# A change to a kernel

A Trainium2 kernel in raw Bass. Each change is traced through the code before it is run; then its result is given, and at the end why.

## The inputs

From the reference program:

~~~python
D_MODEL = 1024
BATCH = 1
SEQ = 1024
DEPTH = 1
CHUNK = 64
RNN_WIDTH = 1024
RNN_HEADS = 8
RNN_HEAD_DIM = RNN_WIDTH // RNN_HEADS
CONV_WIDTH = 4
LRU_C = 8.0
SGU_WIDTH = 1024
SGU_GROUPS = 8
SGU_GROUP_DIM = SGU_WIDTH // SGU_GROUPS
SGU_BLOCK = 2 * CHUNK
D_FF = 3 * D_MODEL
FFN_CONV_WIDTH = 3
N_BRANCHES = 2
N_MOD = 6
EPS = 1e-6
IN_COLS = 2 * RNN_WIDTH + 2 * SGU_WIDTH + N_BRANCHES * D_MODEL
kernel_name = "hybrid_rglru_sgu_convffn_block"
_drawn_inputs = setup_inputs
def setup_inputs(seed: int = 0) -> dict:
    key = jax.random.key(seed)
    ks = jax.random.split(key, 26)
    def nrm(k, shape, scale):
        return jax.random.normal(k, shape, jnp.float32) * scale
    a_c = jax.random.uniform(ks[12], (DEPTH, RNN_WIDTH), jnp.float32, 0.9, 0.999)
    s = a_c ** (1.0 / LRU_C)
    lru_lambda = jnp.log(s) - jnp.log1p(-s)
    return {
        "x": nrm(ks[0], (BATCH, SEQ, D_MODEL), 1.0),
        "c": nrm(ks[1], (BATCH, D_MODEL), 1.0),
        "w_ada": nrm(ks[2], (DEPTH, D_MODEL, N_MOD * D_MODEL), D_MODEL ** -0.5),
        "b_ada": nrm(ks[3], (DEPTH, N_MOD * D_MODEL), 0.02),
        "norm_mix_g": 1.0 + nrm(ks[4], (DEPTH, D_MODEL), 0.05),
        "w_in": nrm(ks[5], (DEPTH, D_MODEL, IN_COLS), D_MODEL ** -0.5),
        "rnn_conv_w": nrm(ks[6], (DEPTH, CONV_WIDTH, RNN_WIDTH), CONV_WIDTH ** -0.5),
        "rnn_conv_b": nrm(ks[7], (DEPTH, RNN_WIDTH), 0.02),
        "lru_w_a": nrm(ks[8], (DEPTH, RNN_HEADS, RNN_HEAD_DIM, RNN_HEAD_DIM), RNN_HEAD_DIM ** -0.5),
        "lru_b_a": nrm(ks[9], (DEPTH, RNN_WIDTH), 0.02),
        "lru_w_x": nrm(ks[10], (DEPTH, RNN_HEADS, RNN_HEAD_DIM, RNN_HEAD_DIM), RNN_HEAD_DIM ** -0.5),
        "lru_b_x": nrm(ks[11], (DEPTH, RNN_WIDTH), 0.02),
        "lru_lambda": lru_lambda,
        "sgu_ln_g": 1.0 + nrm(ks[13], (DEPTH, SGU_WIDTH), 0.05),
        "sgu_ln_b": nrm(ks[14], (DEPTH, SGU_WIDTH), 0.02),
        "sgu_w_s": nrm(ks[15], (DEPTH, SGU_GROUPS, SGU_BLOCK, SGU_BLOCK), SGU_BLOCK ** -0.5),
        "sgu_b_s": 1.0 + nrm(ks[16], (DEPTH, SGU_GROUPS, SGU_BLOCK), 0.1),
        "w_branch_a": nrm(ks[17], (DEPTH, RNN_WIDTH, D_MODEL), RNN_WIDTH ** -0.5),
        "w_branch_b": nrm(ks[18], (DEPTH, SGU_WIDTH, D_MODEL), SGU_WIDTH ** -0.5),
        "w_out": nrm(ks[19], (DEPTH, D_MODEL, D_MODEL), D_MODEL ** -0.5),
        "norm_ffn_g": 1.0 + nrm(ks[20], (DEPTH, D_MODEL), 0.05),
        "w_up": nrm(ks[21], (DEPTH, D_MODEL, 2 * D_FF), D_MODEL ** -0.5),
        "ffn_conv_w": nrm(ks[22], (DEPTH, FFN_CONV_WIDTH, 2 * D_FF), FFN_CONV_WIDTH ** -0.5),
        "ffn_conv_b": nrm(ks[23], (DEPTH, 2 * D_FF), 0.02),
        "w_down": nrm(ks[24], (DEPTH, D_FF, D_MODEL), D_FF ** -0.5),
        "norm_final_g": 1.0 + nrm(ks[25], (D_MODEL,), 0.05),
    }
def setup_inputs(seed=0):
    import zlib
    import numpy as np
    out = dict(_drawn_inputs(seed))
    spreads = {}
    factors = {'lru_b_a': 38.301,
     'lru_b_x': 8.0,
     'sgu_ln_g': 6.996,
     'sgu_ln_b': 28.588,
     'ffn_conv_b': 6.072,
     'rnn_conv_b': 3.577,
     'sgu_b_s': 3.564,
     'norm_ffn_g': 2.725}
    for name, (base, spread) in spreads.items():
        noise = np.random.default_rng([zlib.crc32(name.encode()), seed]).standard_normal(out[name].shape)
        drawn = base * np.exp(spread * noise) if base else spread * noise
        out[name] = __import__('jax').numpy.asarray(drawn.astype(out[name].dtype))
    for name, factor in factors.items():
        out[name] = (out[name] * factor).astype(out[name].dtype)
    return out
~~~

## The kernel

This version passes the check below. Parts that the changes do not touch are left out, as marked.

~~~python
from contextlib import ExitStack
import concourse.bass as bass
from concourse import mybir
F32 = mybir.dt.float32
F32R = mybir.dt.float32r
ALU = mybir.AluOpType
ACT = mybir.ActivationFunctionType
AX = mybir.AxisListType.X
P = 128
HALF = 512
EPS = 1e-6
LRU_C = 8.0
def build(nc, a, out):
    _, S, D = a["x"].shape
    KT = D // P
# ... lines 16 to 31 left out
    for t, rows in enumerate(ROWS):
# ... lines 33 to 54 left out
    with ExitStack() as ctx:
        def sem(name):
            return ctx.enter_context(nc.semaphore(name))
        BASE = (nc.sbuf_base + 31) // 32 * 32
        KB = 1024
        TILE = 4 * S
        OFF = {}
        at = BASE
        for name, size in (("H", 8 * 2 * TILE), ("Y", 8 * 2 * TILE), ("X", 8 * TILE),
                           ("WRAW", 2 * TILE), ("WSP", 4 * TILE), ("T", 4 * TILE), ("BD", 3 * KB),
                           ("C", 4 * KB + 512)):
# ... lines 66 to 69 left out
        def place(name, shape, dt, region, offset=0):
            return nc.alloc_sbuf_tensor_at(name, [P] + shape, dt, offset=OFF[region] + offset)
        QUAD = 8 * HALF * 4
        KH = KT // 2
        HALF_OP = KH * P * 4
        def quad(name, region, offset):
            return place(name, [2, KH, HALF], F32R, region, offset)
        yq = place("yq", [4, 2, KH, HALF], F32R, "Y")
# ... lines 78 to 80 left out
        t1w, t2w = (place(n, [KH, HALF], F32, "H", i * QUAD + QUAD // 2) for i, n in enumerate(("t1w", "t2w")))
        hq = place("hq", [4, 2, KH, HALF], F32R, "MY")
# ... lines 83 to 85 left out
        v1w, v2w, v3w = (place(n, [KH, HALF], F32, "MH", i * QUAD + QUAD // 2) for i, n in enumerate(("v1w", "v2w", "v3w")))
        raw = [place(f"raw{i}", [KH, P], F32, r, o) for i, (r, o) in enumerate(
            [("WRAW", i * HALF_OP) for i in range(4)] + [("T", 0), ("T", HALF_OP)])]
        wop = [place(f"wop{i}", [2, KH, P], F32R, "WSP", 2 * i * HALF_OP) for i in range(4)]
        snap_p1 = place("snap_p1", [HALF], F32, "T", 3 * TILE)
        snap_p5 = place("snap_p5", [HALF], F32, "T", 3 * TILE + 4 * HALF)
        snap_u2 = place("snap_u2", [HALF], F32, "BD")
        snap_u2r = place("snap_u2r", [HALF], F32, "T", 2 * TILE)
        xtok = place("xtok", [NB, D], F32, "Y")
        ada_w = [place(f"ada_w{i}", [KT, HALF], F32, r, o * QUAD) for i, (r, o) in enumerate(
            [("H", 0), ("Y", 3), ("H", 1), ("Y", 2)])]
        x0T = place("x0T", [KT, S], F32, "H", 2 * QUAD)
        tn = place("tn", [KT, S], F32, "X")
# ... lines 99 to 105 stand in the diff
        xc_split = place("xc_split", [2, S], F32R, "X")
        xc = [place(f"xc{i}", [S], F32, "X", (3 - i) * TILE) for i in range(2)]
        gg = [place(f"gg{i}", [S], F32, "X", (4 + i) * TILE) for i in range(2)]
        th, m2 = (place(n, [S], F32, "X", (6 + i) * TILE) for i, n in enumerate(("th", "m2")))
        la_a = place("la_a", [S], F32, "H", 3 * QUAD)
        ti = [place(f"ti{i}", [S], F32, "H", 3 * QUAD + (1 + i) * TILE) for i in range(2)]
# ... lines 112 to 114 left out
        tg = [place(f"tg{i}", [S], F32, "T", (1 + i) * TILE) for i in range(2)]
        ws_raw = place("ws_raw", [G, P], F32, "T", 1 * TILE)
        sbias = place("sbias", [G, P], F32, "H", 3 * QUAD + TILE)
        vhat = place("vhat", [G, P], F32, "H", 3 * QUAD + 2 * TILE)
        wsT = place("wsT", [G, P], F32, "H", 3 * QUAD + 3 * TILE)
        YA_AT = {"b11": ("H", 3), "b22": ("Y", 0), "t1": ("H", 0), "t2": ("H", 1), "t3": ("H", 2), "b21": ("Y", 2), "t4": ("Y", 1)}
        ya_quad = {part: quad(f"ya_{part}", r, o * QUAD) for part, (r, o) in YA_AT.items()}
        ya_raw = {part: place(f"ya_raw_{part}", [KH, HALF], F32, r, o * QUAD + QUAD // 2) for part, (r, o) in YA_AT.items()}
        ya_pair = [place("ya_pair0", [2, S], F32, "T", TILE), place("ya_pair1", [3, S], F32, "H", 3 * QUAD)[:, 0:3:2, :]]
        ma = place("ma", [KH, S], F32, "Y", 3 * QUAD)
        yb_split = [place(f"yb_split{k}", [2, S], F32R, "H", ((3 + k // 2) % 4) * QUAD + k % 2 * 2 * TILE) for k in range(KT)]
        merged_split = place("merged_split", [KT, 2, S], F32R, "MH")
        xT = place("xT", [KT, S], F32, "X")
        mt = place("mt", [S], F32, "T", 3 * TILE)
        to1q, to2q, to3q, to4q = (quad(f"to{i + 1}q", "MY", at * QUAD) for i, at in enumerate((3, 0, 1, 2)))
        to2_last = place("to2_last", [HALF], F32, "T", 3 * TILE)
        snap_o1, snap_o5 = (place(n, [HALF], F32, "T", TILE + i * 4 * HALF) for i, n in enumerate(("snap_o1", "snap_o5")))
        sq_o = place("sq_o", [S], F32, "T", 2 * TILE)
        ada_ring = [place(f"ada_ring{i}", [D], F32, "Y", QUAD + at * TILE) for i, at in enumerate((0, 1, 3))]
        ada_acc = place("ada_acc", [D], F32, "Y", QUAD + 2 * TILE)
        QC = 2 * P
        quarter_ring = [place(f"quarter_ring{i}", [QC], F32, "H", 3 * QUAD + i * 4 * QC) for i in range(4)]
        quarter_acc = place("quarter_acc", [QC], F32, "BD", 2 * KB)
        n22, n12 = (place(n, [KH, HALF], F32, "MH", (i + 1) * QUAD) for i, n in enumerate(("n22", "n12")))
        HID_AT = [("MH", 3 * QUAD), ("MH", 3 * QUAD + QUAD // 2), ("T", TILE), ("MH", 0)]
        hid = [place(f"hid{i}", [2, S], F32R, r, o) for i, (r, o) in enumerate(HID_AT)]
        hidw = [place(f"hidw{i}", [2, S], F32, r, o) for i, (r, o) in enumerate(HID_AT)]
        part_b = [place(f"part_b{i}", [2, HALF], F32R, r, o) for i, (r, o) in enumerate(HID_AT)]
        part_t = [place(f"part_t{i}", [2, HALF], F32R, r, o) for i, (r, o) in enumerate(HID_AT)]
        raw_t = [place(f"raw_t{i}", [2, HALF], F32, r, o) for i, (r, o) in enumerate(HID_AT)]
        part_3 = [place(f"part_3{i}", [2, HALF], F32R, r, o + TILE) for i, (r, o) in enumerate(HID_AT)]
        DK = 2
        D_SIZE = 2 * DK * HALF * 4
# ... lines 148 to 150 left out
        dq = [place(f"dq{i}", [2, DK, HALF], F32, r, o * D_SIZE) for i, (r, o) in enumerate(D_AT)]
        q = place("q", [S], F32, "T", 3 * TILE)
        sq = place("sq", [S], F32, "MY", 3 * QUAD)
        diag = place("diag", [NB, P], F32, "MY", 3 * QUAD + TILE)
        n11_rows, n21 = place("n11_rows", [KH, S], F32, "MH", 3 * QUAD), place("n21", [KH, HALF], F32, "T", TILE)
        n11 = n11_rows[:, :, 0:HALF]
        qf = place("qf", [S], F32, "MH", QUAD)
        sqf = [place(f"sqf{i}", [HALF], F32, "MH", QUAD + TILE + i * 4 * HALF) for i in range(4)]
        fin = place("fin", [KT, S], F32, "MY")
        otok = place("otok", [NB, D], F32, "MY", 8 * TILE)
        coff = [0]
        def const(name, shape, dt=F32):
# ... lines 163 to 165 left out
            t = place(name, shape, dt, "C", coff[0])
# ... lines 167 to 169 left out
        ident = const("ident", [P])
        ones = const("ones", [P])
        mod = const("mod", [6 * KT])
# ... lines 173 to 175 left out
        cact = const("cact", [KT])
        hba = const("hba", [KT])
        hbx = const("hbx", [KT])
        la4 = const("la4", [KT])
        la4n = const("la4n", [KT])
        lt = const("lt", [6, KT])
# ... lines 182 to 189 left out
        dsh = const("dsh", [KH])
        assert coff[0] <= 4 * KB + 512, coff[0]
        def C(name, i=0, n=1):
            c0 = col[name] + i
# ... lines 194 to 202 stand in the diff
            return t[:, :, :].rearrange("p h (b t) -> p (h b) t", t=P)
        consts_made, eps_made, param_T, param_col = sem("consts_made"), sem("eps_made"), sem("param_T"), sem("param_col")
        x_landed = [sem(f"x_landed{i}") for i in range(4)]
        rows_landed = [sem(f"rows_landed{i}") for i in range(2)]
        ada_landed = [[sem(f"ada_landed{p}_{i}") for i in range(2)] for p in range(4)]
# ... lines 208 to 215 stand in the diff
        raw_land = [sem(f"raw_land{i}") for i in range(6)]
        s_made, snapped, joined = sem("s_made"), sem("snapped"), sem("joined")
        bd_landed, bd_hi, bd_lo, bd_done = (sem(x) for x in ("bd_landed", "bd_hi", "bd_lo", "bd_done"))
        tap0, conv_done, xc_hi, xc_lo = (sem(x) for x in ("tap0", "conv_done", "xc_hi", "xc_lo"))
        gelu_done, gates_read, ach, th_ready, w1_ready = (sem(x) for x in ("gelu_done", "gates_read", "scalar_step", "th_ready", "w1_ready"))
        m2_ready, msq_ready, tail_step, scanned, y_ready = (sem(x) for x in ("m2_ready", "msq_ready", "tail_step", "scanned", "y_ready"))
        ya_spilled = [sem(f"ya_spilled{i}") for i in range(2)]
        tg_ready, tg_spilled, tg_back = sem("tg_ready"), [sem(f"tg_spilled{i}") for i in range(2)], [sem(f"tg_back{i}") for i in range(2)]
        zv_ready, ws_landed, ws_masked, ws_psum, ws_ready = (sem(x) for x in ("zv_ready", "ws_landed", "ws_masked", "ws_psum", "ws_ready"))
        r_psum, sbias_ready = sem("r_psum"), sem("sbias_ready")
        v_psum, var_ready, sd_ready, vhat_ready, mix_psum, mixed_ready, zu_ready, yb_ready = (
            sem(x) for x in ("v_psum", "var_ready", "sd_ready", "vhat_ready", "mix_psum", "mixed_ready",
                             "zu_ready", "yb_ready"))
        kept_back, ya_hi, ya_lo = [sem(f"kept_back{i}") for i in range(2)], sem("ya_hi"), sem("ya_lo")
        yb_hi, yb_lo, ma_done, mb_done, mg_hi, mg_lo = (
            sem(x) for x in ("yb_hi", "yb_lo", "ma_done", "mb_done", "mg_hi", "mg_lo"))
        ring_landed, ring_used = [sem(f"ring_landed{s}") for s in range(4)], sem("ring_used")
        ada_sum, ada_psum, mod_ready = (
            sem(x) for x in ("ada_sum", "ada_psum", "mod_ready"))
        x2_ready, sq2_ready, q2_added = (sem(x) for x in ("x2_ready", "sq2_ready", "q2_added"))
        x2_half, sq2_half, q2_half = sem("x2_half"), sem("sq2_half"), sem("q2_half")
        half_done = sem("half_done")
        ss_ready, ss_root, diag_ready, rbc_ready, nt_ready = (
            sem(x) for x in ("ss_ready", "ss_root", "diag_ready", "rbc_ready", "nt_ready"))
        dsh_ready, t_made = sem("dsh_ready"), sem("t_made")
        tap0ab, taps_done = sem("tap0ab"), sem("taps_done")
        ga_ready, g_ready, hid_hi, hid_lo = (sem(x) for x in ("ga_ready", "g_ready", "hid_hi", "hid_lo"))
        part_raw, part_hi, part_lo = sem("part_raw"), sem("part_hi"), sem("part_lo")
        part_out = [sem(f"part_{n}_out") for n in ("b", "t", "3")]
        block_landed = [sem(f"block_landed{i}") for i in range(7)]
        tile_done, down_used, fin_ready, sqf_ready, qf_added = (
            sem(x) for x in ("tile_done", "down_used", "fin_ready", "sqf_ready", "qf_added"))
        o_psum, o_act, o_dve, stored = (sem(x) for x in ("o_psum", "o_act", "o_dve", "stored"))
        H = [slice(h * HALF, (h + 1) * HALF) for h in range(2)]
# ... lines 250 to 345 left out
        def prev_unit(pos, kind, back=1):
# ... lines 347 to 376 left out
        def _(sp):
            def cols(w, c):
                return w[:, :, c:c + P]
            def load_rows(t):
                for name, n in ROWS[t]:
                    c0 = col[name] - t * P
                    sp.dma_start(prow[c0:c0 + n, t, :], row_src[name]).then_inc(rows_landed[min(t, 1)], 16)
            def load_x(i):
                sp.dma_start(xtok[:, 2 * i:2 * i + 2, :], x_tok[:, 2 * i:2 * i + 2, :]).then_inc(x_landed[i], 16)
            def load_modulation(p):
                c0 = (D if p in SCALE_PARTS else 0) + p // 2 * HALF
                for i, k in enumerate((slice(0, KH), slice(KH, KT))):
                    sp.dma_start(ada_w[p][:, k, :], w_ada[:, k, c0:c0 + HALF]).then_inc(ada_landed[p][i], 16)
            def weights(pos, start=0, stop=4):
                kind, u = item = SEQ[pos]
                for name, slot, freed_by in loads[item][start:stop]:
# ... lines 393 to 402 left out
                    else:
                        row, half = int(name[1]) - 1, int(name[2]) - 1
                        w, c0 = {"R": (w_in, row * D + u * P), "ZU": (w_in, 2 * D + (2 * u + row) * P),
# ... lines 406 to 611 left out
        @block.gpsimd
        def _(pool):
            nc.gpsimd.memset(ident[:, :], 0.0).then_inc(consts_made, 1)
            pool.wait_ge(consts_made, 1)
# ... lines 616 to 621 stand in the diff
                a11, a21, a22, a12, s1 = (raw[at[x][0]][:, 0:depth[n0], :] for x in ("A11", "A21", "A22", "A12", "S1"))
                if 0 in parts:
                    if at["S1"][1] is not None:
                        pool.wait_ge(f_lo, at["S1"][1] + 1)
# ... lines 626 to 664 left out
        def _(pe):
            PRODUCTS = ((0, 0), (0, 1), (1, 0))
            def token_sums(psum, h, q=q):
                for j in range(HB):
                    last = nc.tensor.matmul(psum[:, j:j + 1], q[:, h * HALF + j * P:h * HALF + (j + 1) * P],
                                            ones[:, 0:1], start=True, stop=True)
                last.then_inc(ss_ready, 1)
            def norm_scale(h):
                pe.wait_ge(diag_ready, h + 1)
                nc.tensor.matmul(ps[3][:, h, :], ones[:, :],
# ... lines 675 to 679 left out
            def param_columns(t):
                n = sum(n for _, n in ROWS[t])
                return nc.tensor.transpose(ps[0][:, min(t, 1), t * P:t * P + n], prow[0:n, t, :], ident[0:n, 0:n])
            for i in range(NB):
# ... lines 684 to 687 left out
                for m in range(KT):
                    last = nc.tensor.transpose(blocks(ps[XSLOT[i % 3]])[:, m, :], xtok[:, i, m * P:(m + 1) * P], ident[:, :])
                last.then_inc(xT_psum, 1)
# ... lines 691 to 694 left out
            for t in range(1, len(ROWS)):
                last = param_columns(t)
            last.then_inc(param_T, 1)
            pe.wait_ge(cact_ready, 1)
            def column_sums(acc, n, psum):
# ... lines 700 to 744 stand in the diff
                if pos < 2:
                    return
                pe.wait_ge(*outputs_read(pos - 2, tile))
                now = pos - 1
# ... lines 749 to 759 left out
            def three(bank, left, lk, right, rk, first, last, onto=False):
                for w, x in PRODUCTS:
                    done = nc.tensor.matmul(bank, left[:, w, lk, :], right[:, x, rk, :],
                                            start=(first and w == 0 and x == 0), stop=(last and w == 1),
                                            skip_group_check=onto)
                return done
            def product7(bank, n, right, onto=False, row_ready=None):
                ready(n)
                for k in range(depth[n]):
                    if row_ready is not None and k in row_ready:
                        pe.wait_ge(*row_ready[k])
# ... lines 771 to 836 left out
            def normed(k, x, h):
                return BLOCKS[k // KH][h][:, x, k % KH, :]
            FIRST = BANKS[0] + BANKS[1]
            def first_gates():
# ... lines 841 to 870 left out
                pe.wait_ge(s1_ready, 2)
                part_columns(3)
                pe.wait_ge(shift_ready, 2)
# ... lines 874 to 879 left out
            def block_diag(m, banks):
# ... lines 881 to 883 left out
                for j in range(2):
                    for w, x in PRODUCTS:
                        for h in range(2):
                            last = nc.tensor.matmul(banks[j][:, h, :], bd_split[:, w, j, :], xc_split[:, x, H[h]],
                                                    start=(w == 0 and x == 0), stop=(w == 1))
                    last.then_inc(bd_done, 1)
            def between(pos, w):
# ... lines 891 to 894 left out
                if SEQ[pos] == ("ZV", 1) and w == 2:
                    pe.wait_ge(*outputs_read(pos - 1, 0))
                    pe.wait_ge(ws_masked, 1)
                    for g in range(G):
                        last = nc.tensor.transpose(blocks(past[0])[:, g, :], ws_raw[:, g, :], ident[:, :])
                    last.then_inc(ws_psum, 1)
                if SEQ[pos] == ("ZV", 2) and w == 2:
                    pe.wait_ge(*outputs_read(pos - 1, 0))
                    pe.wait_ge(ws_ready, 1)
                    for h in range(2):
                        last = nc.tensor.matmul(past[0][:, h, :], ones[:, :],
                                                wsT[:, 4 * h:4 * h + 4, :].rearrange("p g t -> p (g t)"), start=True, stop=True)
                    last.then_inc(r_psum, 1)
                if pos - 1 in QUARTER_AT:
                    j = QUARTER_AT[pos - 1]
                    if w == 2:
                        pe.wait_ge(*outputs_read(pos - 1, 1))
                        pe.wait_ge(*quarter_used(j, KT - 1))
                        column_sums(quarter_acc, QC // P, past[1][:, 0, 0:QC // P]).then_inc(ada_psum, 1)
                    if w == 4:
                        pe.wait_ge(mod_ready, j + 1)
                if pos in V_BLOCK:
                    b = V_BLOCK[pos]
                    if w == 1:
# ... lines 919 to 921 left out
                        for g in range(G):
                            last = nc.tensor.transpose(blocks(past[0])[:, g, :], vv[:, g, b * P:(b + 1) * P], ident[:, :])
                        last.then_inc(v_psum, 1)
                    if w == 4:
# ... lines 926 to 928 left out
                        for g in range(G):
                            last = nc.tensor.matmul(blocks(past[1])[:, g, :], vhat[:, g, :], wsT[:, g, :], start=True, stop=True)
                        last.then_inc(mix_psum, 1)
# ... lines 932 to 934 left out
            def branch_free(pos):
                def free(s):
                    set_free(pos, s)
                    if s == 1 and pos in SUMS_AT:
# ... lines 939 to 941 left out
                        column_sums(ada_acc, KT, BANKS[(pos - 1) % 2][0][:, 0, 0:KT]).then_inc(ada_psum, 1)
# ... lines 943 to 976 left out
            def proj_unit(pos):
                act_t, val_t = BANKS[pos % 2]
                i, n0, snaps = SEQ[pos][1], first_op[SEQ[pos]], 3 * block_unit[SEQ[pos]]
                rows = [None] * 7
                if i == 0:
                    rows = [{0: (mg_lo, KT - 3), KH - 1: (mg_lo, KT - 1)}]
# ... lines 983 to 1110 left out
            def out_block(i):
# ... lines 1112 to 1122 left out
                for m in range(KT):
                    if i % HB == 0:
                        pe.wait_ge(fin_ready, KT * (i // HB) + m + 1)
                    last = nc.tensor.transpose(blocks(psum)[:, m, :], fin[:, m, i * P:(i + 1) * P], ident[:, :])
                last.then_inc(o_psum, 1)
# ... lines 1128 to 1145 left out
        def _(act):
            epsc = eps_t[:, 0:1]
            def hi(n):
                slot, landed, count = slot_of[n]
                act.wait_ge(landed, count)
                if n >= 4:
                    act.wait_ge(*used_at[n - 4])
                nc.scalar.activation(wop[n % 4][:, 0, 0:depth[n], :], raw[slot][:, 0:depth[n], :], ACT.Copy).then_inc(f_hi, 1)
            def snap(pos, i):
# ... lines 1155 to 1166 left out
                nc.scalar.activation(dst[:, :], src, ACT.Copy).then_inc(snapped, 1)
            def param_copy(t):
                n = sum(n for _, n in ROWS[t])
                nc.scalar.activation(pc[:, t * P:t * P + n], ps[0][:, min(t, 1), t * P:t * P + n], ACT.Copy)\
                    .then_inc(param_col, 1)
            for c in range(4):
# ... lines 1173 to 1178 left out
                for i in (2 * c, 2 * c + 1):
                    if COPIER[i] == 0:
                        act.wait_ge(xT_psum, i + 1)
                        nc.scalar.activation(x0T[:, :, i * P:(i + 1) * P], blocks(ps[XSLOT[i % 3]]), ACT.Copy)\
                            .then_inc(xT_copied[0], 1)
                if c == 1:
# ... lines 1185 to 1187 left out
                    nc.scalar.activation(cact[:, :], C("c", 0, KT), ACT.Tanh, scale=0.5).then_inc(silu_t, 1)
                    act.wait_ge(lam_e, 1)
                    nc.scalar.activation(lt[:, 1, :], lt[:, 0, :], ACT.Exp, scale=-1.0).then_inc(lam_e, 1)
                    act.wait_ge(eps_made, 1)
                    nc.scalar.activation(sd[:, :], epsc, ACT.Sqrt)
            act.wait_ge(x_squared, NB)
            nc.scalar.activation(rs[:, :], ss[:, :], ACT.Sqrt, bias=epsc, scale=1.0 / D).then_inc(x_root, 1)
# ... lines 1195 to 1205 stand in the diff
                                     tn[:, k, :].rearrange("p (h t) -> p h t", t=HALF), ACT.Identity,
                                     bias=mod[:, k:k + 1]).then_inc(norm_hi, 1)
            u_of = ((t1q, t1w[:, :, :], 1), (t2q, t2w[:, :, :], 2), (t3q, tn[:, 0:KH, H[1]], 4), (t4q, tn[:, KH:KT, H[0]], 3))
            def u_high(i):
# ... lines 1210 to 1216 left out
                if i in (0, 3):
                    nc.scalar.activation(dst[:, 0, :, :], src, ACT.Copy).then_inc(sum_hi, 1)
                else:
                    for k in range(KH):
                        bias = mod[:, KH + k:KH + k + 1] if i == 1 else dsh1[:, k:k + 1]
# ... lines 1222 to 1235 stand in the diff
            act.wait_ge(shift_ready, 2)
            norm_high(KH)
            hi(7)
            norm_high(KH + 1)
            norm_high(KT - 2)
            norm_high(KT - 1)
# ... lines 1242 to 1265 left out
            def conv_start(pos):
# ... lines 1267 to 1272 left out
                nc.scalar.activation(xc[m % 2][:, :], flat(BANKS[pos % 2][0]), ACT.Identity, bias=C("rnn_conv_b", m),
                                     scale=C("rnn_conv_w", (CW - 1) * KT + m)).then_inc(tap0, 1)
# ... lines 1275 to 1280 left out
            def block_diag_high(m):
# ... lines 1282 to 1284 left out
                nc.scalar.activation(bd_split[:, 0, :, :], bd_raw[:, :, :], ACT.Copy).then_inc(bd_hi, 1)
            def conv_high(m):
# ... lines 1287 to 1289 left out
                nc.scalar.activation(xc_split[:, 0, :], xc[m % 2][:, :], ACT.Copy).then_inc(xc_hi, 1)
            def gate_pair(m, banks):
                if m == 0:
                    act.wait_ge(lru_consts, 4)
# ... lines 1294 to 1303 left out
            def decay(m, weights, n):
# ... lines 1305 to 1307 left out
                nc.scalar.activation(th[:, :], la_a[:, :], ACT.Tanh, bias=la4n[:, m:m + 1],
                                     scale=la4n[:, m:m + 1]).then_inc(ach, 1)
                act.wait_ge(ach, 2 * m + 1)
                nc.scalar.activation(la_a[:, :], la_a[:, :], ACT.Exp, bias=la4[:, m:m + 1],
                                     scale=la4[:, m:m + 1]).then_inc(ach, 1)
# ... lines 1313 to 1342 left out
            def ya_high(part):
                act.wait_ge(block_landed[BLOCK_ORDER.index(part)], 16)
                nc.scalar.activation(ya_quad[part][:, 0, :, :], ya_raw[part][:, :, :], ACT.Copy).then_inc(ya_hi, 1)
            def yb_high(k):
                act.wait_ge(yb_ready, k + 1)
                act.wait_ge(*used_at[first_op["A", 3] + (0, 1, 2, 4)[k // 2]])
                nc.scalar.activation(yb_split[k][:, 0, :], vv[:, k, :], ACT.Copy).then_inc(yb_hi, 1)
# ... lines 1350 to 1358 left out
            for pos in range(2, AT["B", 0]):
# ... lines 1360 to 1363 left out
                for w in range(7):
# ... lines 1365 to 1382 left out
                    if w == 3:
                        if pos == 2:
                            gate_tanh(1, 1)
                        if SEQ[pos] == ("ZV", 1):
                            act.wait_ge(ws_psum, 1)
                            nc.scalar.activation(wsT[:, :, :], blocks(BANKS[(pos - 1) % 2][0]), ACT.Copy).then_inc(ws_ready, 1)
# ... lines 1389 to 1408 left out
            def merged_high(t):
# ... lines 1410 to 1414 left out
                nc.scalar.activation(merged_split[:, row_of(t), 0, :], xT[:, row_of(t), :], ACT.Copy).then_inc(mg_hi, 1)
# ... lines 1416 to 1428 left out
            def to_high(part):
# ... lines 1430 to 1435 left out
                nc.scalar.activation(dst[:, 0], src, ACT.Copy).then_inc(sum_hi, 1)
# ... lines 1437 to 1494 left out
            def norm_high(n):
                h, k = divmod(n, KT)
                act.wait_ge(nt_ready, n + 1)
                scaled, piece = ((n11, n21), (n12, n22))[h][k // KH][:, k % KH, :], ((h11, h21), (h12, h22))[h][k // KH]
                nc.scalar.activation(piece[:, 0, k % KH, :], scaled, ACT.Identity,
                                     bias=mod[:, 3 * KT + k:3 * KT + k + 1]).then_inc(norm_hi, 1)
# ... lines 1501 to 1516 left out
            def tap(u, s, pos):
# ... lines 1518 to 1529 left out
                nc.scalar.activation(hidw[slot][:, 1 - s, :], flat(BANKS[pos % 2][s]), ACT.Identity, bias=C("ffn_conv_b", f),
                                     scale=C("ffn_conv_w2", f)).then_inc(tap0ab, 1)
# ... lines 1532 to 1535 left out
            def hid_high(u):
                slot = hid_slot(u)
                act.wait_ge(g_ready, u + 1)
                nc.scalar.activation(hid[slot][:, 0, :], hidw[slot][:, 1, :], ACT.Copy).then_inc(hid_hi, 1)
            def part_high(j, part):
# ... lines 1541 to 1564 left out
                nc.scalar.activation(dst[:, 0, :], src, ACT.Copy).then_inc(part_hi, 1)
            def t_high(i):
# ... lines 1567 to 1572 left out
                nc.scalar.activation(dst[:, 0, :, :], src[:, :, :], ACT.Copy).then_inc(sum_hi, 1)
# ... lines 1574 to 1644 left out
            def finish(i):
# ... lines 1646 to 1650 left out
                nc.scalar.activation(fin[:, m, H[h]], xT[:, m, H[h]], ACT.Identity, scale=C("norm_final_g", m))\
# ... lines 1652 to 1672 left out
        def _(dve):
            V = nc.vector
            steps = [0]
            def step_number(ins):
                steps[0] += 1
                ins.then_inc(vch, 1)
                return steps[0]
            def step(ins):
                dve.wait_ge(vch, step_number(ins))
            def lo(n):
                dve.wait_ge(f_hi, n + 1)
                kd = depth[n]
                V.tensor_tensor(wop[n % 4][:, 1, 0:kd, :], raw[slot_of[n][0]][:, 0:kd, :], wop[n % 4][:, 0, 0:kd, :].bitcast(F32),
                                ALU.subtract).then_inc(f_lo, 1)
# ... lines 1687 to 1695 left out
                dve.wait_ge(*used_at[left])
                dve.wait_ge(snapped, base + taken)
                V.tensor_tensor(out_b, in_b, kept[:, :], ALU.add).then_inc(joined, 1)
            def modulation(dst, part, g, k0=0, k1=KT):
# ... lines 1700 to 1706 stand in the diff
                    dve.wait_ge(xT_psum, i + 1)
                    V.tensor_copy(x0T[:, :, i * P:(i + 1) * P], blocks(ps[XSLOT[i % 3]])).then_inc(xT_copied[1], 1)
                if i == 3:
                    dve.wait_ge(silu_t, 1)
                    step(V.tensor_scalar(cact[:, :], cact[:, :], 1.0, 0.5, ALU.add, ALU.mult))
                    V.tensor_tensor(cact[:, :], cact[:, :], C("c", 0, KT), ALU.mult).then_inc(cact_ready, 1)
                    step(V.tensor_scalar(lt[:, 2, :], lam, -1.0, None, ALU.mult))
                    V.tensor_tensor(lt[:, 0, :], lt[:, 2, :], lam, ALU.max).then_inc(lam_e, 1)
# ... lines 1715 to 1736 stand in the diff
                    dve.wait_ge(ada_landed[p][k // KH], 16)
                    if k == mine[0]:
                        ins = V.tensor_scalar(acc[:, :], ada_w[p][:, k, :], cact[:, k:k + 1], None, ALU.mult)
                    else:
                        ins = V.scalar_tensor_tensor(acc[:, :], ada_w[p][:, k, :], cact[:, k:k + 1], acc[:, :], ALU.mult, ALU.add)
                    if k == mine[-1]:
                        ins.then_inc(acc_ready, 1)
                    else:
                        step(ins)
# ... lines 1746 to 1764 stand in the diff
                    for e in range(2):
                        dve.wait_ge(xT_copied[e], COPIER.count(e))
                V.scalar_tensor_tensor(tn[:, k, :], x0T[:, k, :], s1[:, k:k + 1], rbc0[:, :], ALU.mult, ALU.mult).then_inc(tn_ready, 1)
            def norm_low(k):
                dve.wait_ge(norm_hi, k + 1)
                low = yq[:, 0:4:3, :, k, :] if k < KH else yq[:, 1:3, :, k - KH, :]
                V.scalar_tensor_tensor(low[:, :, 1, :], tn[:, k, :].rearrange("p (h t) -> p h t", t=HALF), mod[:, k:k + 1],
                                       low[:, :, 0, :].bitcast(F32), ALU.add, ALU.subtract).then_inc(norm_lo, 1)
# ... lines 1773 to 1775 left out
            def u_low(i):
# ... lines 1777 to 1783 left out
                else:
                    for k in range(KH):
                        bias = mod[:, KH + k:KH + k + 1] if i == 1 else dsh1[:, k:k + 1]
                        dve.wait_ge(sum_hi, (KH + 1) * (i - 1) + k + 2)
# ... lines 1788 to 1815 stand in the diff
            dve.wait_ge(shift_ready, 2)
            V.tensor_tensor(dsh1[:, :], mod[:, KH:KT], mod[:, 0:KH], ALU.subtract).then_inc(dsh_ready, 1)
            lo(6)
# ... lines 1819 to 1825 stand in the diff
            norm_low(6)
            norm_low(7)
            u_sum(t1w[:, :, :], tn[:, 0:KH, H[1]], tn[:, 0:KH, H[0]])
            dve.wait_ge(u_made, 1)
            u_sum(t2w[:, :, :], tn[:, KH:KT, H[1]], t1w[:, :, :])
            u_low(0)
# ... lines 1832 to 1838 stand in the diff
            lo(10)
            u_sum(tn[:, 0:KH, H[1]], tn[:, KH:KT, H[1]], tn[:, 0:KH, H[1]])
            def conv(m, banks, weights, n):
                x, src = xc[m % 2], flat(banks[0])
                dve.wait_ge(tap0, m + 1)
                for d in range(1, CW):
# ... lines 1845 to 1847 left out
                    tap = V.scalar_tensor_tensor(x[:, d:S], src[:, 0:S - d], C("rnn_conv_w", (CW - 1 - d) * KT + m), x[:, d:S],
                                                 ALU.mult, ALU.add)
                    if d < CW - 2:
                        step(tap)
# ... lines 1852 to 1878 left out
            def quarter_piece(j, k):
# ... lines 1880 to 1882 left out
                if k == 0:
                    V.tensor_scalar(w[:, :], w[:, :], cact[:, 0:1], None, ALU.mult).then_inc(ring_used, 1)
                else:
# ... lines 1886 to 1889 left out
                    V.scalar_tensor_tensor(dst[:, :], w[:, :], cact[:, k:k + 1], before[:, :], ALU.mult, ALU.add)\
                     .then_inc(ring_used, 1)
            def quarter_columns(j, bank):
                n, c0 = QC // P, 2 * KT + QC // P * j
                dve.wait_ge(ada_psum, j + 1)
                V.tensor_tensor(mod[:, c0:c0 + n], bank[:, 0, 0:n], C("b_ada", c0, n), ALU.add).then_inc(mod_ready, 1)
# ... lines 1896 to 1910 left out
            def mix_bias(bank):
                dve.wait_ge(r_psum, 1)
                dve.wait_ge(ws_landed, 32)
                for g in range(G):
                    last = V.scalar_tensor_tensor(sbias[:, g, :], blocks(bank)[:, g, :], C("sgu_ln_b", g), sbias[:, g, :],
                                                  ALU.mult, ALU.add)
                last.then_inc(sbias_ready, 1)
# ... lines 1918 to 1960 left out
            for pos in range(2, AT["B", 0]):
# ... lines 1962 to 1966 left out
                for w in range(7):
# ... lines 1968 to 2022 left out
                        if w == 6:
                            gate_a(5)
                            yb_low(7)
                    if item == ("A", 0) and w == 5:
# ... lines 2027 to 2035 stand in the diff
            def ada_piece(e, k):
                slot, landed = ring_place(e, k)
                acc, w, used_before = ada_acc, ada_ring[slot], EARLY + KT * (e - 2) + k
                dve.wait_ge(ring_landed[slot], landed)
                if k == 0:
                    if e > 2:
                        dve.wait_ge(ada_psum, QUARTERS + e - 2)
                    V.tensor_scalar(acc[:, :], w[:, :], cact[:, 0:1], None, ALU.mult).then_inc(ring_used, 1)
                else:
                    dve.wait_ge(ring_used, used_before)
                    V.scalar_tensor_tensor(acc[:, :], w[:, :], cact[:, k:k + 1], acc[:, :], ALU.mult, ALU.add)\
# ... lines 2047 to 2050 left out
            def mod_part(e, bank):
                dve.wait_ge(ada_psum, QUARTERS + e - 1)
                V.tensor_tensor(mod[:, (e + 2) * KT:(e + 3) * KT], bank[:, 0, 0:KT], C("b_ada", (e + 2) * KT, KT), ALU.add)\
                 .then_inc(mod_ready, 1)
            def gate_b(t):
# ... lines 2056 to 2060 left out
                step(V.scalar_tensor_tensor(mt[:, :], tg[t % 2][:, :], 1.0, flat(BANKS[AT["B", t // 2] % 2][t % 2]),
# ... lines 2062 to 2248 left out
            V.tensor_tensor(dsh[:, :], mod[:, 3 * KT + KH:4 * KT], mod[:, 3 * KT:3 * KT + KH], ALU.subtract).then_inc(dsh_ready, 1)
# ... lines 2250 to 2533 left out
~~~

## The check

Each version is built for the chip and then run in the instruction-level simulator with its race detector on. The run must end, and the outputs must be finite and agree with the reference within bounds. A version can fail by a data race, a semaphore race, a deadlock, NaN or inf, wrong values, a read of memory that it has not written, or a refusal by the build. The simulator fills memory that was never written with NaN and refuses most reads of bytes that still belong to an earlier tile. The race detector takes semaphore waits and drains, with what follows from them, as order. Queue order serves between TensorE's matmuls and transposes, except in the row-tile case below; on another engine it does not order a compute instruction's write after an earlier compute instruction's read, whatever the distance. It also counts as data races, when nothing orders them, two engines on one PSUM bank and 32-partition quadrant, reads included; two matmuls from different row tiles of one tiling mode into one bank and quadrant; and two Pool instructions in which different Q7 cores both read or both write the same 16 partitions, the cores being counted from each operand's start partition. A wait on an engine's compute instruction covers its earlier compute instructions. Most reads of SBUF or PSUM bytes last written under another tensor's name are refused, padding included.

## Change 1, to the kernel above

~~~diff
--- before.py
+++ after.py
@@ -99,7 +99,6 @@
         sq0 = place("sq0", [S], F32, "T", 1 * TILE)
         prow = place("prow", [4, P], F32, "T", 2 * TILE)
         diag0 = place("diag0", [NB, P], F32, "T", 3 * TILE)
-        mod_row = place("mod_row", [HALF], F32, "T", 2 * TILE + 4 * HALF)
         rbc0 = place("rbc0", [S], F32, "T", 1 * TILE)
         part_acc = [place(f"part_acc{i}", [HALF], F32, r, o + i % 2 * 4 * HALF) for i, (r, o) in enumerate(
             [("WSP", 3 * TILE), ("WSP", 3 * TILE), ("T", 3 * TILE), ("T", 3 * TILE)])]
@@ -194,9 +193,10 @@
             return pc[:, c0:c0 + n]
         XSLOT = (1, 2, 3)
         SCALE_PARTS = (0, 2)
-        PE_ROWS = ((0, 1, 2, 4), (3, 4, 5), (), ())
+        PE_ROWS = ((0, 1, 2, 4), (2, 3, 4, 5, 6), (), ())
         COPIER = (1, 1, 0, 1, 1, 1, 1, 1)
         ps = [ctx.enter_context(nc.psum_tensor(f"ps{i}", [P, 2, HALF], F32)) for i in range(4)]
+        COLUMNS = [(ps[2][:, 0, :] if p == 1 else ps[3][:, 1, :])[:, KH * p:KH * p + KH] for p in range(4)]
         def flat(t):
             return t[:, :, :].rearrange("p h t -> p (h t)")
         def blocks(t):
@@ -208,8 +208,9 @@
         xT_psum, xT_copied = sem("xT_psum"), [sem("xT_copied_act"), sem("xT_copied_dve")]
         x_squared, x_root, x_diag, x_rbc = sem("x_squared"), sem("x_root"), sem("x_diag"), sem("x_rbc")
         vch, silu_t, cact_ready, lam_e, lru_consts = (sem(x) for x in ("vector_step", "silu_t", "cact_ready", "lam_e", "lru_consts"))
-        rbc_kept, acc_ready, row_sum, row_ready, cols_ready, s1_ready, shift_ready = (
-            sem(x) for x in ("rbc_kept", "acc_ready", "row_sum", "row_ready", "cols_ready", "s1_ready", "shift_ready"))
+        rbc_kept, acc_ready, cols_ready, s1_ready, shift_ready = (
+            sem(x) for x in ("rbc_kept", "acc_ready", "cols_ready", "s1_ready", "shift_ready"))
+        log_root, log_step = sem("log_root"), sem("log_step")
         tn_ready, norm_hi, norm_lo, spilled = sem("tn_ready"), sem("norm_hi"), sem("norm_lo"), sem("spilled")
         u_made, sum_hi, sum_lo = sem("u_made"), sem("sum_hi"), sem("sum_lo")
         f_hi, f_lo, used = sem("f_hi"), sem("f_lo"), sem("used")
@@ -616,6 +617,26 @@
             nc.gpsimd.affine_select(out=ident[:, :], in_=ident[:, :], compare_op=ALU.not_equal, fill=1.0, base=0,
                                     pattern=[[-1, P]], channel_multiplier=1).then_inc(consts_made, 1)
             nc.gpsimd.memset(ones[:, :], 1.0).then_inc(consts_made, 1)
+            lam, TERMS, logs = C("lru_lambda", 0, KT), 9, [0]
+            def log_next(ins):
+                logs[0] += 1
+                ins.then_inc(log_step, 1)
+                pool.wait_ge(log_step, logs[0])
+            pool.wait_ge(log_root, 1)
+            log_next(nc.gpsimd.tensor_tensor(lt[:, 1, :], lt[:, 1, :], lt[:, 2, :], ALU.mult))
+            log_next(nc.gpsimd.tensor_tensor(lt[:, 2, :], lt[:, 1, :], lt[:, 1, :], ALU.mult))
+            log_next(nc.gpsimd.tensor_scalar(lt[:, 3, :], lt[:, 2, :], 1.0 / (2 * TERMS + 1), 1.0 / (2 * TERMS - 1), ALU.mult, ALU.add))
+            for j in range(TERMS - 2, -1, -1):
+                log_next(nc.gpsimd.tensor_tensor(lt[:, 3, :], lt[:, 3, :], lt[:, 2, :], ALU.mult))
+                log_next(nc.gpsimd.tensor_scalar(lt[:, 3, :], lt[:, 3, :], 1.0 / (2 * j + 1), None, ALU.add))
+            log_next(nc.gpsimd.tensor_tensor(lt[:, 3, :], lt[:, 3, :], lt[:, 1, :], ALU.mult))
+            log_next(nc.gpsimd.tensor_scalar(lt[:, 3, :], lt[:, 3, :], -2.0, None, ALU.mult))
+            log_next(nc.gpsimd.tensor_scalar(lt[:, 4, :], lam, 0.0, None, ALU.min))
+            log_next(nc.gpsimd.tensor_tensor(lt[:, 4, :], lt[:, 3, :], lt[:, 4, :], ALU.add))
+            nc.gpsimd.tensor_scalar(la4[:, :], lt[:, 4, :], LRU_C / 2, None, ALU.mult).then_inc(lru_consts, 1)
+            nc.gpsimd.tensor_scalar(la4n[:, :], lt[:, 4, :], -LRU_C / 2, None, ALU.mult).then_inc(lru_consts, 1)
+            nc.gpsimd.tensor_scalar(hba[:, :], C("lru_b_a", 0, KT), 0.5, None, ALU.mult).then_inc(lru_consts, 1)
+            nc.gpsimd.tensor_scalar(hbx[:, :], C("lru_b_x", 0, KT), 0.5, None, ALU.mult).then_inc(lru_consts, 1)
             def weight_sums(item, parts=(0, 1)):
                 n0, at = first_op[item], s_slots[item]
                 made = 4 * block_unit[item]
@@ -700,45 +721,36 @@
                 for j in range(n):
                     last = nc.tensor.matmul(psum[:, j:j + 1], acc[:, j * P:(j + 1) * P], ones[:, 0:1], start=True, stop=True)
                 return last
-            ROW_IN = (ps[3], ps[2])
-            COLS = ps[3][:, 1, :]
             def keep_busy(n, tile):
                 for _ in range(n):
-                    nc.tensor.matmul(COLS, ident[:, :], tile, start=True, stop=True)
-            def modulation_rows(p, rows):
+                    nc.tensor.matmul(ps[3][:, 1, :], ident[:, :], tile, start=True, stop=True)
+            def piece_columns(p, rows):
                 for k in rows:
                     pe.wait_ge(ada_landed[p][k // KH], 16)
-                    nc.tensor.matmul(ROW_IN[p][0:1, 0, :], cact[:, k:k + 1], ada_w[p][:, k, :],
-                                     start=(k == PE_ROWS[p][0]), stop=False)
-            def add_row(p):
-                pe.wait_ge(acc_ready, p + 1)
-                nc.tensor.matmul(ROW_IN[p][0:1, 0, :], ones[:, 0:1], part_acc[p][:, :], start=False, stop=True).then_inc(row_sum, 1)
-            def row_to_columns(p):
-                pe.wait_ge(row_ready, p + 1)
-                for j in range(KH):
-                    last = nc.tensor.matmul(COLS[:, KH * p + j:KH * p + j + 1], mod_row[0:1, j * P:(j + 1) * P], ones[0:1, 0:1],
-                                            start=True, stop=True)
-                last.then_inc(cols_ready, 1)
+                    for j in range(KH):
+                        nc.tensor.matmul(COLUMNS[p][:, j:j + 1], ada_w[p][:, k, j * P:(j + 1) * P], cact[:, k:k + 1],
+                                         start=(k == PE_ROWS[p][0] and j == 0), stop=False, skip_group_check=True)
             def part_columns(p):
                 pe.wait_ge(acc_ready, p + 1)
-                column_sums(part_acc[p], KH, COLS[:, KH * p:KH * p + KH]).then_inc(cols_ready, 1)
+                for j in range(KH):
+                    last = nc.tensor.matmul(COLUMNS[p][:, j:j + 1], part_acc[p][:, j * P:(j + 1) * P], ones[:, 0:1],
+                                            start=not PE_ROWS[p], stop=True, skip_group_check=True)
+                last.then_inc(cols_ready, 1)
             pe.wait_ge(xT_copied[1], COPIER[:6].count(1))
             keep_busy(1, xtok[:, 0, 0:HALF])
-            modulation_rows(0, PE_ROWS[0])
+            piece_columns(0, PE_ROWS[0][:3])
             pe.wait_ge(x_diag, 1)
             for h in range(2):
                 norm = nc.tensor.matmul(ps[1][:, h, :], ones[:, :],
                                         diag0[:, HB * h:HB * h + HB, :].rearrange("p b t -> p (b t)"),
                                         start=True, stop=True)
             norm.then_inc(x_rbc, 1)
-            add_row(0)
-            modulation_rows(1, PE_ROWS[1][:1])
+            piece_columns(0, PE_ROWS[0][3:])
             pe.wait_ge(param_col, len(ROWS))
-            row_to_columns(0)
-            modulation_rows(1, PE_ROWS[1][1:])
-            add_row(1)
+            part_columns(0)
+            piece_columns(1, PE_ROWS[1])
+            part_columns(1)
             pe.wait_ge(s1_ready, 1)
-            row_to_columns(1)
             pe.wait_ge(shift_ready, 1)
             keep_busy(1, ada_w[0][:, 0, :])
             def set_free(pos, tile):
@@ -1195,11 +1207,6 @@
             act.wait_ge(param_T, 2)
             for t in range(1, len(ROWS)):
                 param_copy(t)
-            def row_copy(p):
-                act.wait_ge(row_sum, p + 1)
-                if p:
-                    act.wait_ge(cols_ready, p)
-                nc.scalar.activation(mod_row[0:1, :], (ps[3], ps[2])[p][0:1, 0, :], ACT.Copy).then_inc(row_ready, 1)
             def norm_high(k):
                 act.wait_ge(tn_ready, k + 1)
                 nc.scalar.activation(yq[:, 0:4:3, 0, k, :] if k < KH else yq[:, 1:3, 0, k - KH, :],
@@ -1222,14 +1229,10 @@
                         nc.scalar.activation(dst[:, 0, k, :], src[:, k, :], ACT.Identity, bias=bias).then_inc(sum_hi, 1)
             act.wait_ge(x_rbc, 1)
             nc.scalar.activation(rbc0[:, :], flat(ps[1]), ACT.Copy).then_inc(rbc_kept, 1)
-            row_copy(0)
-            hi(0)
-            row_copy(1)
-            hi(1)
+            for n in range(3):
+                hi(n)
             act.wait_ge(shift_ready, 1)
-            norm_high(0)
-            hi(2)
-            for k in range(1, KH):
+            for k in range(KH):
                 norm_high(k)
             for n in range(3, 7):
                 hi(n)
@@ -1700,7 +1703,6 @@
                 return V.scalar_tensor_tensor(dst[:, k0:k1], mod[:, part * KT + k0:part * KT + k1], 1.0, C(g, k0, k1 - k0),
                                               ALU.add, ALU.mult)
             lam = C("lru_lambda", 0, KT)
-            TERMS = 9
             V.memset(eps_t[:, :], EPS).then_inc(eps_made, 1)
             for i in range(NB):
                 if COPIER[i] == 1:
@@ -1715,22 +1717,7 @@
             def log_start():
                 dve.wait_ge(lam_e, 2)
                 step(V.tensor_scalar(lt[:, 2, :], lt[:, 1, :], 2.0, None, ALU.add))
-                step(V.reciprocal(lt[:, 2, :], lt[:, 2, :]))
-                step(V.tensor_tensor(lt[:, 1, :], lt[:, 1, :], lt[:, 2, :], ALU.mult))
-                step(V.tensor_tensor(lt[:, 2, :], lt[:, 1, :], lt[:, 1, :], ALU.mult))
-                step(V.tensor_scalar(lt[:, 3, :], lt[:, 2, :], 1.0 / (2 * TERMS + 1), 1.0 / (2 * TERMS - 1), ALU.mult, ALU.add))
-            def log_terms(*terms):
-                for j in terms:
-                    step(V.tensor_tensor(lt[:, 3, :], lt[:, 3, :], lt[:, 2, :], ALU.mult))
-                    step(V.tensor_scalar(lt[:, 3, :], lt[:, 3, :], 1.0 / (2 * j + 1), None, ALU.add))
-            def log_end():
-                step(V.tensor_tensor(lt[:, 3, :], lt[:, 3, :], lt[:, 1, :], ALU.mult))
-                step(V.tensor_scalar(lt[:, 4, :], lam, 0.0, None, ALU.min))
-                step(V.scalar_tensor_tensor(lt[:, 4, :], lt[:, 3, :], -2.0, lt[:, 4, :], ALU.mult, ALU.add))
-                V.tensor_scalar(la4[:, :], lt[:, 4, :], LRU_C / 2, None, ALU.mult).then_inc(lru_consts, 1)
-                V.tensor_scalar(la4n[:, :], lt[:, 4, :], -LRU_C / 2, None, ALU.mult).then_inc(lru_consts, 1)
-                V.tensor_scalar(hba[:, :], C("lru_b_a", 0, KT), 0.5, None, ALU.mult).then_inc(lru_consts, 1)
-                V.tensor_scalar(hbx[:, :], C("lru_b_x", 0, KT), 0.5, None, ALU.mult).then_inc(lru_consts, 1)
+                V.reciprocal(lt[:, 2, :], lt[:, 2, :]).then_inc(log_root, 1)
             def mod_pieces(p, ks):
                 acc, mine = part_acc[p], [k for k in range(KT) if k not in PE_ROWS[p]]
                 for k in ks:
@@ -1746,19 +1733,20 @@
             def mod_columns(p):
                 dve.wait_ge(cols_ready, p + 1)
                 c0 = (KT if p in SCALE_PARTS else 0) + p // 2 * KH
-                return V.tensor_tensor(mod[:, c0:c0 + KH], ps[3][:, 1, KH * p:KH * p + KH], C("b_ada", c0, KH), ALU.add)
+                return V.tensor_tensor(mod[:, c0:c0 + KH], COLUMNS[p], C("b_ada", c0, KH), ALU.add)
             def scale_columns(p):
                 step(mod_columns(p))
                 ins = modulation(s1, 1, "norm_mix_g", p // 2 * KH, p // 2 * KH + KH)
                 ins.then_inc(s1_ready, 1)
                 dve.wait_ge(s1_ready, p // 2 + 1)
             dve.wait_ge(cact_ready, 1)
+            mod_pieces(0, (3,))
             log_start()
             dve.wait_ge(x_root, 1)
             step(V.reciprocal(rs[:, :], rs[:, :]))
             V.tensor_tensor(diag0[:, :, :], ident[:, :].unsqueeze(1).to_broadcast([P, NB, P]),
                             rs[:, :].unsqueeze(2).to_broadcast([P, NB, P]), ALU.mult).then_inc(x_diag, 1)
-            mod_pieces(0, (3, 5, 6, 7))
+            mod_pieces(0, (5, 6, 7))
             def normed(k):
                 if k == 0:
                     dve.wait_ge(rbc_kept, 1)
@@ -1788,28 +1776,26 @@
                         last = V.scalar_tensor_tensor(dst[:, 1, k, :], src[:, k, :], bias, dst[:, 0, k, :].bitcast(F32),
                                                       ALU.add, ALU.subtract)
                     last.then_inc(sum_lo, 1)
-            mod_pieces(1, (0, 1, 2))
-            log_terms(7, 6)
+            mod_pieces(1, (0, 1))
             scale_columns(0)
-            mod_pieces(1, (6, 7))
             normed(0)
+            normed(1)
+            mod_pieces(1, (7,))
+            normed(2)
             lo(0)
-            normed(1)
             mod_columns(1).then_inc(shift_ready, 1)
             lo(1)
-            normed(2)
+            normed(3)
             norm_low(0)
             lo(2)
-            norm_low(1)
-            normed(3)
-            norm_low(2)
-            norm_low(3)
-            lo(3)
+            for k in range(1, KH):
+                norm_low(k)
             mod_pieces(2, range(KT))
             mod_pieces(3, range(2))
+            lo(3)
+            mod_pieces(3, range(2, KT))
+            scale_columns(2)
             lo(4)
-            scale_columns(2)
-            mod_pieces(3, range(2, KT))
             normed(4)
             mod_columns(3).then_inc(shift_ready, 1)
             lo(5)
@@ -1819,7 +1805,6 @@
             norm_low(4)
             normed(5)
             lo(7)
-            log_terms(5)
             norm_low(5)
             normed(6)
             normed(7)
@@ -1832,7 +1817,6 @@
             dve.wait_ge(u_made, 2)
             dve.wait_ge(norm_lo, KT)
             u_sum(tn[:, KH:KT, H[0]], tn[:, KH:KT, H[0]], t2w[:, :, :])
-            log_terms(4)
             lo(8)
             lo(9)
             u_low(1)
@@ -2027,9 +2011,6 @@
                         lo(n0 + 7)
                     if (w or m is None) and not (item == ("A", 0) and w == 4):
                         lo(n0 + w + 3)
-                    if pos == 2 and w == 6:
-                        log_terms(3, 2, 1, 0)
-                        log_end()
                     if pos in QUARTER_AT:
                         for k in (QUARTER_OPS if QUARTER_AT[pos] else FIRST_OPS)[w]:
                             quarter_piece(QUARTER_AT[pos], k)
~~~

### Trace

1. Hunks in order.
- `mod_row` goes from T.
- `PE_ROWS[1]` becomes (2,3,4,5,6). `COLUMNS` is new: p=1 in `ps[2][:,0,4:8]`; p=0,2,3 in `ps[3][:,1,:]` at columns 0:4, 8:12, 12:16.
- Semaphores `row_sum` and `row_ready` go; `log_root` and `log_step` come, so the count is unchanged.
- Pool receives the log series and `la4`, `la4n`, `hba`, `hbx`.
- PE builds modulation columns directly, without a row and a transpose.
- ACT loses `row_copy`; `hi(0..2)` come before the `shift_ready` wait.
- DVE loses the series and reorders `mod_pieces`, `normed`, `lo` and `scale_columns`.

2. Do the written bits give the right sums in `piece_columns(0)`? `keep_busy` first writes all of `ps[3][:,1,:]` with start. At k=0, j=0, `start=(k == PE_ROWS[p][0] and j == 0)` is true. The Trainium skill's PSUM page says a starting matmul clears bits over the whole 2 KiB bank on the quadrants written, here all four. j=1,2,3 at k=0 then overwrite, and k=1,2,4 add. `part_columns(0)` has `start=not PE_ROWS[p]` = False and adds rows 3,5,6,7. No other start enters that bank in between, since the norm matmul goes to `ps[1]`. For p=1 the start falls at k=2, j=0, then 3 to 6 add, and DVE supplies 0, 1, 7. Each covers all eight k once. For p=2,3 the start is True on every column, which is the old `column_sums`; nothing accumulates there.

3. Are the operands of these products legal? Stationary `ada_w[p][:,k,j*P:(j+1)*P]` is [128,128] and moving `cact[:,k:k+1]` is [128,1], both F32 in SBUF; the output is [128,1]. The product is w.T @ c, which is the column wanted. Legal.

4. Who else touches the banks? Transposes i=2,5 use `ps[3]`; the PE wait `xT_copied[1]` ≥ 5 covers DVE copies 0,1,3,4,5. The wait for ACT's copy of i=2 before i=5 is in left-out lines. `ps[2]` carries i=7, copied by DVE. `piece_columns(1)` comes after `part_columns(0)`, which waits `acc_ready` ≥ 1, issued on DVE after that copy; the wait covers earlier DVE instructions. DVE reads `COLUMNS[0]` while PE writes `ps[2]`: another bank. `COLUMNS[1]` is read before `shift_ready` 1, which PE awaits before going on. `keep_busy` at the end writes `ps[3]` bank 1 after `s1_ready` 1. No conflict is left here.

5. Does DVE feed the counts without a cycle? `mod_pieces(0,(3,))` starts with `mine[0]`=3; (5,6,7) ends with 7, so `acc_ready`=1. `mod_pieces(1,(0,1))` needs no signal from PE. `scale_columns(0)` waits `cols_ready` 1, which needs `acc_ready` 1 and `param_col`. `mod_pieces(1,(7,))` gives `acc_ready` 2, PE gives `cols_ready` 2, `mod_columns(1)` gives `shift_ready` 1. `normed(0)` waits `rbc_kept` from ACT, which ACT gives before `hi(0)`. `lo(0)` waits `f_hi` 1 from `hi(0)`, now ahead of ACT's `shift_ready` wait. This closes as a chain. `normed` runs 0,1,2,3 and `norm_low` 0,1,2,3, so both counts keep their index order.

6. Is `part_acc` overwritten early? `part_acc[0,1]` share `wop[3]` at WSP 12 KiB. `hi(3)` follows ACT's `shift_ready` wait, which follows `cols_ready` 2, hence PE's reads. `hi(0..2)` write bytes 0 to 12 KiB only. `part_acc[2]` overlays `diag0`, read before `x_rbc`, and DVE passed `rbc_kept`. `ada_w[1]` lies under `yq[3]`: `norm_high(0)` writes it after `shift_ready` 1, behind PE's k=6 and DVE's k=7 reads. Ordered.

7. `lo(3)` and `lo(4)` move later; `lo(4)` now follows `scale_columns(2)`, which needs `cols_ready` 3 from `part_columns(2)`. Would PE need operand 4 before it? The call is in left-out lines of `first_gates`. The printed `part_columns(3)` comes after `s1_ready` 2, and `lo(5)` followed `shift_ready` 2 already. ps[3] bank 1 is still the column store there. Nothing printed shows a cycle.

8. Pool chain. DVE's reciprocal of `lt[:,2]` increments `log_root`; its wait `lam_e` 2 covers ACT's `lt[:,1]`. Pool waits `log_root` 1, then every step increments `log_step` and waits for its own number. The series: y, y², first term 1/19, 1/17; j=7 gives 1/15, down to j=0 giving 1; times y; times -2; plus min(lam,0). The removed calls covered 7,6,5,4,3..0, so values agree. No Pool operand is in PSUM. `lru_consts` reaches 4 from the last four, whose outputs are disjoint, and ACT waits for the full 4. DVE's earlier read of `lt[:,1]` is a waited `step`. Sound for `lt`.

9. Pool also reads `lam`, `C("lru_b_a")` and `C("lru_b_x")` in `pc`, written by ACT's `param_copy(t)`. `lam` was read by DVE at i=3 behind `silu_t`, so it must be in row tile 0. For the two biases, Pool's only outside wait is `log_root`, and DVE's chain up to it includes `lam_e` and `cact_ready` but neither `x_root` nor the `param_col` counts of `param_copy(1..)`. ACT runs `param_copy(1..)` after `x_root`. If the biases lie in tile 1 or later, nothing orders that write before Pool's read; the distance in time would not count. If they lie in tile 0 beside `c` and `lru_lambda`, the `lam` chain covers them. `ROWS` is left out, so this cannot be decided from the printed lines.

10. Does Pool's block stall others? `weight_sums` now waits behind `log_root`, which depends on the first modulation DMA, `cact` and ACT's Exp, none of which wait on Pool sums. No cycle.

11. Weighing. Bits, counts, overlays and the log values close. Two open points rest on unseen lines: the tile holding `lru_b_a` and `lru_b_x` (a data race if not tile 0), and the place of `part_columns(2)` (a hang). The riskiest new access is Pool's read of `C("lru_b_a", 0, KT)`, closed by `pool.wait_ge(log_root, 1)` only if those rows are in tile 0. The forecast is a pass, with a data race the main alternative.

Verdict before the run: it passes the check (chance of passing: 62 in 100).

### Result

The version passed the check. It also gave the right result on a Trainium2 chip.

## Why change 1 passed

A near version failed with a data race:

~~~text
RaceCondition: Single-core race (core 0)
READ(pc_209) without proper synchronization with prior op WRITE(pc_209) which is Activation instruction #15, but this READ is only synchronized with Activation instructions through #14.
Prior Instruction I-10866 : ACT Activation wait:S[param_T]>=2 out=[dt.float32@pc_209_set+128:[[512, 128], [1, 96]]] in=[dt.float32@ps0_set+640:[[1024, 128], [1, 96]], 0, 1, 0] func=ActivationFunctionType.Copy  update:S[param_col]++1
[cut]
~~~

From that version to this one:

~~~diff
--- before.py
+++ after.py
@@ -747,6 +747,6 @@
             norm.then_inc(x_rbc, 1)
             piece_columns(0, PE_ROWS[0][3:])
+            pe.wait_ge(param_col, len(ROWS))
             part_columns(0)
-            pe.wait_ge(param_col, len(ROWS))
             piece_columns(1, PE_ROWS[1])
             part_columns(1)
~~~

The easiest break is DVE reading parameter columns in `pc` before ACT has written them. `scale_columns(0)` takes `C("b_ada", c0, KH)` in `mod_columns`, then `C(g, k0, k1 - k0)` for `norm_mix_g`. DVE itself has no wait there on `param_col`; it waits `cols_ready` 1. The order reaches it through PE: `pe.wait_ge(param_col, len(ROWS))` stands before `part_columns(0)`, whose last matmul increments `cols_ready`. The DVE wait therefore carries ACT's copies with it. DVE's wait on `rbc_kept` would carry them too, but it is in `normed(0)`, after `scale_columns(0)`.

The near version put the PE wait after `part_columns(0)`, so `cols_ready` 1 said nothing about the later copies. Its message names the write: an ACT Copy waiting `param_T` ≥ 2, 96 columns from 128 of `pc`, from `ps0` at 640, which is 512 + 128. That is `param_copy(1)`. The read knew ACT only through #14, not #15. The reader is cut off; likely it is DVE's `b_ada` read, since only the PE order differs.

The rule, that between engines only semaphore waits and drains, with what follows from them, give order, comes from the stated check; the message applies it.

The trace in hindsight. The forecast was right. Step 5 came nearest: "`scale_columns(0)` waits `cols_ready` 1, which needs `acc_ready` 1 and `param_col`". It used this only to exclude a cycle. It did not say that the same chain orders DVE's read of `b_ada` after `param_copy(1)`, and step 11 ranked another access as riskiest.

Step 9 asked the right kind of question about `pc`, but for Pool's reads of the two biases; it rested on left-out `ROWS`. The pass settles that doubt for the detector: those reads are ordered. Step 4 left the copy of i=2 to left-out lines and step 7 left the call `part_columns(2)` there; the pass shows no conflict and no hang from either. Steps 2, 6 and 8 recount correctly.

To carry over. When a rewrite replaces the instruction that increments a semaphore, list every buffer whose order the consumer drew through that producer's earlier waits, and check that each such wait still stands before the new increment. Here a PE wait on `param_col` protected DVE's reads of `pc`.
